# A change to a kernel

A Trainium2 kernel in raw Bass. Each change is traced through the code before it is run; then its result is given, and at the end why.

## The inputs

From the reference program:

~~~python
D_MODEL = 2048
BATCH = 1
SEQ = 256
DEPTH = 2
CHUNK = 64
N_MIXERS = 2
N_GDN_LAYERS = (DEPTH + 1) // 2
N_S5_LAYERS = DEPTH // 2
GDN_K_HEADS = 16
GDN_V_HEADS = 32
GDN_HEAD_K = 128
GDN_HEAD_V = 128
GDN_CONV = 4
GDN_KEY_DIM = GDN_K_HEADS * GDN_HEAD_K
GDN_VAL_DIM = GDN_V_HEADS * GDN_HEAD_V
GDN_CONV_DIM = 2 * GDN_KEY_DIM + GDN_VAL_DIM
GDN_PROJ_DIM = GDN_CONV_DIM + GDN_VAL_DIM + 2 * GDN_V_HEADS
S5_GROUP_CH = 16
S5_GROUPS = D_MODEL // S5_GROUP_CH
S5_STATE = 64
FF_DIM = 4 * D_MODEL
PLE_DIM = 256
NORM_EPS = 1e-6
L2_EPS = 1e-6
kernel_name = 'hybrid_gdn_s5_stream_encoder'
~~~

The reference program's inputs, by name, type and shape:

~~~text
x: float32 [1, 256, 2048]
p: float32 [2, 1, 256, 256]
norm_mix: float32 [2, 2048]
norm_mlp: float32 [2, 2048]
norm_ple: float32 [2, 2048]
norm_final: float32 [2048]
gdn_w_in: float32 [1, 2048, 12352]
gdn_conv_w: float32 [1, 4, 8192]
gdn_a_log: float32 [1, 32]
gdn_dt_bias: float32 [1, 32]
gdn_o_norm: float32 [1, 128]
gdn_w_out: float32 [1, 4096, 2048]
s5_w_in: float32 [1, 2048, 2048]
s5_lam_re: float32 [1, 128, 64]
s5_lam_im: float32 [1, 128, 64]
s5_log_step: float32 [1, 128]
s5_b_re: float32 [1, 128, 64, 16]
s5_b_im: float32 [1, 128, 64, 16]
s5_c_re: float32 [1, 128, 16, 64]
s5_c_im: float32 [1, 128, 16, 64]
s5_d: float32 [1, 2048]
s5_w_out: float32 [1, 2048, 4096]
mlp_w_up: float32 [2, 2048, 8192]
mlp_w_down: float32 [2, 8192, 2048]
ple_w_proj: float32 [2, 256, 2048]
ple_w_gate: float32 [2, 2048, 2048]
~~~

## The kernel

This version passes the check below. Parts that the changes do not touch are left out, as marked.

~~~python
import math
from contextlib import ExitStack
import concourse.bass as bass
from concourse import mybir
ALU = mybir.AluOpType
ACT = mybir.ActivationFunctionType
F32 = mybir.dt.float32
F32R = mybir.dt.float32r
def span(x, n):
    return slice(x, x + n) if isinstance(x, int) else bass.ds(x, n)
P = 128
NT = 256
# ... lines 13 to 15 left out
KH = 16
# ... lines 17 to 22 left out
V_MIX, V_MLP, V_PLE, V_FIN, V_D = 0, 32, 64, 96, 112
H_BETA, H_NGC, H_BHALF, H_BEXP, H_KD, H_COLS = 0, 4, 8, 12, 14, 16
# ... lines 25 to 39 left out
def trunk(nc, t, out):
    with ExitStack() as ctx:
        S = Sems(nc, ctx)
        def sb(name, shape, dt=F32, scope=ctx):
            return scope.enter_context(nc.sbuf_tensor(name, shape, dt))
        bank = [ctx.enter_context(nc.psum_tensor(f"bank{i}", [P, 512], F32)) for i in range(8)]
        acc = bank[0:2]
        A, B, C, Dk, E, F = bank[2:8]
# ... lines 48 to 67 left out
        ga = sb("ga", [P, 12, 64], F32, g4)
# ... lines 69 to 84 left out
        ident, ones = consts[:, 0:128], consts[:, 128:256]
# ... lines 86 to 89 left out
        def gs(name, shape, dt=F32):
            return sb(name, shape, dt, g1)
        masks = gs("masks", [P, 5, P])
        U, SAME, M16N, ML1, ML2 = (masks[:, i, :] for i in range(5))
        conv_w = gs("conv_w", [P, 4, 64])
        gt = gs("gt", [P, KH, H_COLS])
# ... lines 96 to 101 left out
        g0.close()
        pre = gs("pre", [P, 4, NT + 4])
        y = gs("y", [P, 4, NT])
        z = gs("z", [P, 2, NT])
# ... lines 106 to 118 stand in the diff
            return sb(name, shape, dt, g2)
        raw.append(ls("raw3", [P, KT * P]))
        h = ls("h", [P, KT, NT])
        sqb = ls("sqb", [P, 2, NT])
# ... lines 123 to 159 left out
        gc_dram = nc.dram_tensor("gc_scratch", (2, KH, 2 * P), F32, kind="Internal").ap()
# ... lines 161 to 194 left out
        def gc_rows(r):
            at = gc_dram[:, r, :] if isinstance(r, int) else gc_dram[:, span(r, 1), :].rearrange("b o q -> b (o q)")
# ... lines 197 to 208 left out
        def split_lo(eng, n, q, slot, par):
            eng.wait_ge(S("hi_ready"), 4 * n + q + 1)
            c = slice(q * QK * P, (q + 1) * QK * P)
            eng.tensor_tensor(w_lo[par][:, c], raw[slot][:, c], w_hi[par][:, c].bitcast(F32),
                              ALU.subtract).then_inc(S("lo_ready"), 1)
# ... lines 214 to 225 left out
        def half_copy(eng, n_end, tau, par, first=False, later=0):
            eng.wait_ge(S("weights_used"), 4 * n_end + later)
            if not first:
                eng.wait_ge(S("acc_freed"), tau - 1)
            eng.activation(half[:, par, :], acc[par][:, NT:2 * NT], ACT.Copy).then_inc(S("half_copied"), 1)
        def sum_halves(eng, tau, par, dst):
            eng.wait_ge(S("half_copied"), tau + 1)
            eng.tensor_tensor(dst, acc[par][:, 0:NT], half[:, par, :], ALU.add).then_inc(S("acc_freed"), 1)
# ... lines 234 to 240 left out
        def norm_hi(eng, tile, gain):
            eng.activation(act[:, span(tile, 1), 0:NT], h[:, span(tile, 1), :], ACT.Copy,
                           scale=vec[:, span(tile + gain, 1)]).then_inc(S("norm_hi"), 1)
        def norm_lo(eng, k, tile, gain):
            eng.wait_ge(S("norm_hi"), tile + (KT * k + 1))
            eng.scalar_tensor_tensor(act[:, span(tile, 1), NT:2 * NT], h[:, span(tile, 1), :], vec[:, span(tile + gain, 1)],
                                     act[:, span(tile, 1), 0:NT].bitcast(F32), ALU.mult, ALU.subtract).then_inc(S("act_ready"), 1)
# ... lines 248 to 306 left out
        def _(sp):
# ... lines 308 to 326 left out
            for c in range(2):
                n = GDN_CHUNKS - 2 + c
                col = 8192 + 256 * (KH - 1) + P * c
# ... lines 330 to 365 left out
            def sub_loads(name, i, j):
                n0 = plan[name][0]
                col = lambda step, off: span(i * step + off, P) if not isinstance(i, int) else slice(i * step + off, i * step + off + P)
# ... lines 369 to 382 left out
                if name[:3] == "ple":
                    if l or not isinstance(i, int) or j >= 2:
                        sp.wait_ge(S("projected"), i * 4 + (16 * l + j - 1))
                    sp.dma_start(wp[:, j % 2, :, :], w_pp_d[l][:, :, col(512, j * P)]).then_inc(S(f"wp_in{j % 2}"), 16)
# ... lines 387 to 425 left out
        def _(pe):
# ... lines 427 to 441 left out
            pe.transpose(F[:, P:P + 64], rows[0:64, 4, :], ident[0:64, 0:64]).then_inc(S("vectors_turned"), 1)
            pe.wait_ge(S("params_in"), 16 * N_PARAMS)
            pe.transpose(A[:, 0:P], rows[:, 0, :], ident).then_inc(S("vectors_turned"), 1)
# ... lines 445 to 464 left out
            def squared_lengths(r):
                pe.wait_ge(S("sq_ready"), r + 1)
                pe.matmul(Dk[:, :], ones, sq[:, :, :].rearrange("p m q -> p (m q)"), start=True, stop=True).then_inc(S("ssum"), 1)
            def key_products(r):
                pe.wait_ge(S("qkn_ready"), r + 1)
                for b in range(2):
                    mm = pe.matmul(F[:, b * P:(b + 1) * P], kq[:, 1, b, :], kq[:, 1, b, :], start=True, stop=True)
                mm.then_inc(S("kk_done"), 1)
            kq = qkn[:, :, :].rearrange("p (a b) q -> p a b q", a=2)
            for n in range(4):
                for q in range(QUARTERS):
# ... lines 476 to 478 left out
                    if n == 2 and q == 1:
                        pe.wait_ge(S("setup_vectors"), 8)
                        pe.transpose(F[0:64, 0:P], ga[:, 0, :], ident).then_inc(S("gc_turned"), 1)
                if n == 1:
# ... lines 483 to 485 left out
                    g_all = ga[:, 8, :]
# ... lines 487 to 493 left out
            def four(bk, lhs, rhs, name, turn_=False):
                for m in range(4):
                    if turn_:
                        mm = pe.transpose(bk[:, m * P:(m + 1) * P], lhs[:, m, :], ident)
# ... lines 498 to 522 stand in the diff
                    four(C, P4T, P4, "power_done")
                    w("o_normed")
# ... lines 525 to 562 stand in the diff
                    for b in range(2):
# ... lines 564 to 601 stand in the diff
                    for hd in range(2):
                        dst = B[:, hd * NT + P:hd * NT + 2 * P]
                        pe.matmul(dst, state[:, hd, :], qeT[:, hd, :], start=True, stop=False)
                        if hd == 0:
                            w("VN_ready", 2, 2)
                        mm = pe.matmul(dst, VN[:, 2 + hd, :], qkT[:, 2 + hd, :], start=False, stop=True)
                    mm.then_inc(S("chunk_done"), 1)
                elif s == 16:
                    w("osq_ready")
                    pe.matmul(E[:, :], ones, osq[:, :, :].rearrange("p m q -> p (m q)"), start=True, stop=True).then_inc(S("osum_done"), 1)
            def head(r, last):
                for s in range(24):
                    if s < 8 or not last:
# ... lines 615 to 617 left out
                    if s == 16 and not last:
                        squared_lengths(r + 1)
                    core(r, s)
                    if s == 21 and not last:
# ... lines 622 to 625 left out
            def turn_p(l):
                pe.wait_ge(S("p_in"), 16 * (l + 1))
                for e in range(2):
                    for b in range(2):
                        mm = pe.transpose(E[:, e * NT + b * P:e * NT + (b + 1) * P], pn[:, b, e * P:(e + 1) * P], ident)
# ... lines 631 to 665 left out
            def outputs(ct, i, j):
# ... lines 667 to 670 left out
                for a in range(4):
                    dst = (C, Dk)[j % 2][:, a * 64:(a + 1) * 64]
# ... lines 673 to 705 left out
            for name, (n0, t0, rounds, chunks, tiles) in plan.items():
# ... lines 707 to 726 left out
                def product_round(i):
                    for j in range(2 if name == "s5out" and isinstance(i, int) else 0, 4):
# ... lines 729 to 732 left out
                        for q in range(QUARTERS):
                            if name in norm_of and j == 0 and isinstance(i, int):
                                pe.wait_ge(S("act_ready"), 1 + KT * norm_of[name] + QK * (q + 1))
                            if name == "gout" and j == 0 and q == 0:
                                pe.wait_ge(S("mid_lo"), 1 + KH)
# ... lines 738 to 777 left out
        def _(se):
# ... lines 779 to 786 left out
            def A_(dst, src, f=ACT.Copy, **kw):
                return se.activation(dst, src, f, **kw)
# ... lines 789 to 797 left out
            for dst, src, name in params:
                se.dma_start(dst, src, allow_slow_non_contiguous=dst.shape[-1] == 1).then_inc(S(name), 16)
            se.wait_ge(S("vectors_turned"), 1)
            link(A_(cf[:, 0:2, :].rearrange("p a b -> p (a b)"), F[:, 0:P]))
            A_(cf[:, 2, :], F[:, P:P + 64], ACT.Exp).then_inc(S("vectors_ready"), 1)
# ... lines 803 to 809 left out
            A_(stat[:, 2:4], stat[:, 0:2], ACT.Sqrt, scale=1.0 / D, bias=eps[:, 0:1]).then_inc(S("x_squared"), 1)
            se.wait_ge(S("vectors_turned"), 2)
            A_(vec[:, :], A[:, 0:P]).then_inc(S("vectors_ready"), 1)
# ... lines 813 to 815 left out
            for kt in range(KT):
                se.wait_ge(S("x_turned"), kt // 2 + 1)
                A_(act[:, kt, 0:NT], (C, Dk, E, F)[kt // 2 % 4][:, (kt % 2) * NT:(kt % 2 + 1) * NT],
                   scale=vec[:, V_MIX + kt:V_MIX + kt + 1]).then_inc(S("x_hi"), 1)
# ... lines 820 to 824 left out
            A_(conv_w[:, :, :].rearrange("p a b -> p (a b)"), A[:, P:3 * P]).then_inc(S("vectors_ready"), 1)
            se.wait_ge(S("ba_done"), 1)
            A_(ba_out[:, :], A[:, :]).then_inc(S("ba_out"), 1)
# ... lines 828 to 833 left out
            A_(gv(0), v[:, :, 0, :], ACT.Exp, scale=-1.0).then_inc(S("setup_functions"), 1)
            se.wait_ge(S("setup_vectors"), 4)
            A_(ga[:, 5, :], ga[:, 4, :], ACT.Exp, scale=-1.0).then_inc(S("setup_functions"), 1)
            se.wait_ge(S("setup_vectors"), 5)
            A_(ga[:, 6, :], ga[:, 5, :], ACT.Ln).then_inc(S("setup_functions"), 1)
# ... lines 839 to 842 left out
            A_(cf[:, 12, :], cf[:, 10, :], ACT.Sin, scale=0.5).then_inc(S("setup_functions"), 1)
            A_(cf[:, 13, :], cf[:, 13, :], ACT.Sin).then_inc(S("setup_functions"), 1)
            for g in range(8):
                se.wait_ge(S("x_turned"), 8 + g + 1)
                se.wait_ge(S("x_squared"), 2)
                A_(h0[:, 2 * g:2 * g + 2, :].rearrange("p k n -> p (k n)"), (C, Dk, E, F)[g % 4][:, :]).then_inc(S("h0_ready"), 1)
            se.wait_ge(S("gc_done"), 1)
            A_(ga[:, 9, :], B[:, 0:64], ACT.Exp).then_inc(S("setup_functions"), 1)
            se.wait_ge(S("setup_vectors"), 8)
            A_(ga[:, 11, :], ga[:, 11, :], ACT.Exp).then_inc(S("setup_functions"), 1)
            def gate_tanh(n, par, src, ready, v_ready, first=False):
# ... lines 854 to 856 left out
                A_(tanh[:, par, :], src, ACT.Tanh, scale=0.5).then_inc(S("tanh_ready"), 1)
            fl = lambda a: a[:, :, :].rearrange("p m q -> p (m q)")
            def squares(r, gated):
                se.wait_ge(S("gated"), gated)
                A_(fl(sq), y[:, 0:2, :].rearrange("p a n -> p (a n)"), ACT.Square).then_inc(S("sq_ready"), 1)
            def inverse_lengths(r, o_too):
                se.wait_ge(S("ssum"), r + 1)
                A_(fl(rn), Dk[:, :], ACT.Ln, scale=0.25, bias=eps[:, 0:1]).then_inc(S("lengths_read"), 1)
# ... lines 865 to 867 left out
                A_(fl(rn), fl(rn), ACT.Exp, scale=-0.5).then_inc(S("qk_inverse"), 1)
                if o_too:
                    o_inverse(r - 1)
            def o_lengths(r):
                se.wait_ge(S("osum_done"), r + 1)
                A_(fl(orn), E[:, :], ACT.Ln, scale=1.0 / (128 * 128), bias=eps[:, 0:1]).then_inc(S("o_log"), 1)
            def o_inverse(r):
                se.wait_ge(S("o_log"), r + 2)
                A_(fl(orn), fl(orn), ACT.Exp, scale=-0.5).then_inc(S("o_inverse"), 1)
            def decays(r):
                if isinstance(r, int) and r == 0:
                    se.wait_ge(S("gc_saved"), 32)
                else:
                    se.wait_ge(S("gcr_in"), 16 * r)
                se.wait_ge(S("hs_ready"), r + 1)
                if not isinstance(r, int) or r:
                    se.wait_ge(S("qkT_ready"), r)
                    se.wait_ge(S("qeT_ready"), r)
                for m in range(4):
                    mm = A_(dec[:, m, :], gcr[:, m, :], ACT.Abs, bias=hs[:, H_NGC + m:H_NGC + m + 1])
                mm.then_inc(S("gc_distance"), 1)
                A_(fl(erow), gcr[:, 2:4, :].rearrange("p m q -> p (m q)"), ACT.Exp).then_inc(S("erow_ready"), 1)
                se.wait_ge(S("gc_distance"), r + 1)
                A_(fl(dec), fl(dec), ACT.Exp, scale=-1.0).then_inc(S("dec_ready"), 1)
            for n in range(3):
                half_copy(se, n + 1, n, n % 2, first=n < 2)
                if n == 0:
                    se.wait_ge(S("gc_turned"), 1)
                    A_(gcT[0:64, :], F[0:64, 0:P]).then_inc(S("gc_turned_out"), 1)
# ... lines 897 to 902 left out
                if n == 2:
                    inverse_lengths(0, False)
                    decays(0)
            se.wait_ge(S("h_saved"), 16)
# ... lines 907 to 962 stand in the diff
                    A_(fl(osq), B[:, :], ACT.Square).then_inc(S("osq_ready"), 1)
                elif s == 21:
                    w("oy_ready")
                    A_(mid[:, span(2 * r, 2), 0:NT] if not isinstance(r, int) else mid[:, 2 * r:2 * r + 2, 0:NT],
                       oy[:, :, :].rearrange("p (a m) q -> p a (m q)", a=2)).then_inc(S("mid_hi"), 1)
            def around(r, s, last):
                n = 6 * r
                if s == 0:
                    half_copy(se, n + 4, n + 3, 1)
                elif s == 1:
                    gate_tanh(n + 2, 0, y[:, 2, :], "conv_done", 4 * r + 3)
                elif s == 4:
                    half_copy(se, n + 5, n + 4, 0)
# ... lines 976 to 983 stand in the diff
                    return
                if s == 10:
                    gate_tanh(n + 5, 1, y[:, 0, :], "conv_done", 4 * r + 5)
# ... lines 987 to 995 stand in the diff
                elif s == 17:
                    gate_tanh(n + 7, 1, z[:, 1, :], "acc_freed", n + 8)
                elif s == 20:
                    half_copy(se, n + 9, n + 8, 0)
            def head(r, last):
                for s in range(24):
                    ahead = {17: (17, 18, 19), 18: (), 19: ()}
                    for s_ in ahead.get(s, (s,)):
                        if s_ >= 8 and last:
                            continue
                        c, q = s_ // 4, s_ % 4
                        m = 5 + c
                        if last and c == 1:
# ... lines 1009 to 1020 stand in the diff
                            o_inverse(r)
                        else:
                            inverse_lengths(r + 1, True)
# ... lines 1024 to 1036 left out
            def tile_post(name, i, j, tj):
                n0, t0, rounds, chunks, tiles = plan[name]
                tau = i * tiles + (t0 + tj)
                half_copy(se, i * 4 + (n0 + j + 1), tau, tj % 2, later=3 if name == "s5out" and isinstance(i, int) and j == 0 else 0)
# ... lines 1041 to 1044 left out
                elif name[:3] == "ple":
                    se.wait_ge(S("scaled"), i * 4 + (scaled_before[name] + j + 1))
                    A_(tanh[:, j % 2, :], summed[:, j % 2, :], ACT.Tanh, scale=0.5).then_inc(S("gate_tanh"), 1)
                elif name == "s5out" and j % 2:
                    se.wait_ge(S("acc_freed"), tau + 1)
                    A_(tanh[:, 1, :], summed[:, 1, :], ACT.Tanh, scale=0.5).then_inc(S("glu_tanh"), 1)
# ... lines 1051 to 1054 left out
            def unit_out(v):
# ... lines 1056 to 1058 left out
                A_(b_out[:, :], C[:, :]).then_inc(S("b_copied"), 1)
# ... lines 1060 to 1099 left out
            def gelu(step, ct, j):
                if step == 0:
# ... lines 1102 to 1104 left out
                    A_(gl[:, 0, :], (C, Dk)[j % 2][:, 0:NT], ACT.Square, scale=math.sqrt(0.044715)).then_inc(S("gelu_sq"), 1)
                elif step == 1:
                    se.wait_ge(S("gelu_arg"), ct + 1)
                    A_(gl[:, 0, :], gl[:, 1, :], ACT.Tanh, scale=math.sqrt(2 / math.pi)).then_inc(S("gelu_tanh"), 1)
            def s5_hi(ct, i, j):
                se.wait_ge(S("z_turned"), ct + 1)
                A_(mid[:, idx(ct), 0:NT].rearrange("p o (c t) -> p (o c) t", t=4), (E, F)[j % 2][:, 0:NT].rearrange("p (t c) -> p c t", t=4),
                   scale=0.5).then_inc(S("s5_hi"), 1)
# ... lines 1113 to 1130 left out
            for name, (n0, t0, rounds, chunks, tiles) in plan.items():
                last_phase = name == list(plan)[-1]
                if name[:3] == "ple":
                    l = int(name[3])
                    if l:
                        se.wait_ge(S("p_turned"), 2)
                        A_(pT[:, :, :].rearrange("p e n -> p (e n)"), E[:, :]).then_inc(S("pT_ready"), 1)
# ... lines 1138 to 1375 left out
        def _(ve):
# ... lines 1377 to 1383 left out
            TT, TS, STT = ve.tensor_tensor, ve.tensor_scalar, ve.scalar_tensor_tensor
            ve.wait_ge(S("lam_in"), 16 * LAM_PARAMS)
            ve.tensor_copy(rows[0:64, 4, :].rearrange("p (g q) -> p g q", g=2),
                           ls2[0:64, 0:2].unsqueeze(2).to_broadcast([64, 2, 64])).then_inc(S("steps_ready"), 1)
# ... lines 1388 to 1415 left out
            for kt in range(KT):
                ve.wait_ge(S("x_hi"), 2 * (kt // 2) + 2)
                STT(act[:, kt, NT:2 * NT], (C, Dk, E, F)[kt // 2 % 4][:, (kt % 2) * NT:(kt % 2 + 1) * NT],
                    vec[:, V_MIX + kt:V_MIX + kt + 1], act[:, kt, 0:NT].bitcast(F32), ALU.mult,
                    ALU.subtract).then_inc(S("act_ready0"), 1)
            ve.wait_ge(S("ba_out"), 1)
            TT(ba_hl[:, :, 1, :], ba_w.rearrange("p (k n) -> p k n", k=KT), ba_hl[:, :, 0, :].bitcast(F32),
               ALU.subtract).then_inc(S("ba_lo"), 1)
# ... lines 1424 to 1435 left out
            STT(ga[:, 4, :], ga[:, 3, :], -1.0, ga[:, 3, :], ALU.mult, ALU.max).then_inc(S("setup_vectors"), 1)
# ... lines 1437 to 1444 left out
            TS(ga[:, 5, :], ga[:, 5, :], 1.0, None, ALU.add).then_inc(S("setup_vectors"), 1)
# ... lines 1446 to 1449 left out
            link(STT(c_(8), c_(4), -1.0, c_(4), ALU.mult, ALU.max))
            link(TS(c_(8), c_(8), 1.0, None, ALU.is_lt))
            link(TT(c_(7), c_(7), c_(5), ALU.subtract))
# ... lines 1453 to 1456 left out
            link(STT(ga[:, 7, :], ga[:, 3, :], 0.0, ga[:, 6, :], ALU.max, ALU.add))
            STT(gv(8), gv(7), -1.0, abias[:, 2, :].unsqueeze(1).to_broadcast([P, 2, 32]), ALU.mult,
                ALU.mult).then_inc(S("setup_vectors"), 1)
            for q in range(QUARTERS):
                split_lo(ve, 2, q, 2, 0)
# ... lines 1462 to 1464 left out
            link(STT(c_(12), c_(12), -2.0, c_(13), ALU.mult, ALU.add))
# ... lines 1466 to 1477 left out
            link(TT(c_(8), c_(12), c_(1), ALU.mult))
            link(TT(c_(6), c_(6), c_(8), ALU.subtract))
            TT(s_(4), c_(6), c_(5), ALU.mult).then_inc(S("setup_vectors"), 1)
            ve.wait_ge(S("setup_functions"), 8)
# ... lines 1482 to 1488 stand in the diff
                for b in bs:
                    at = col + 2 * b if len(bs) == 2 else col
                    last = ve.tensor_copy(gt[:, :, at:at + 2], ga[:, i, 32 * b:32 * b + 32].rearrange("p (i h) -> p i h", h=2))
            link(last)
# ... lines 1493 to 1495 left out
            def gate(n, par, dst):
                ve.wait_ge(S("tanh_ready"), n + 1)
                STT(dst, tanh[:, par, :], 1.0, dst, ALU.add, ALU.mult).then_inc(S("gated"), 1)
            def take(n, j):
                sum_halves(ve, n, n % 2, pre[:, j, 3:NT + 3])
            def conv(hd, n, j):
                fi = 4 * hd + j
                tile = (hd, hd + 16, 2 * hd + 32, 2 * hd + 33)[j]
                at = span(tile, 1) if not isinstance(tile, int) else slice(tile, tile + 1)
                ve.tensor_copy(conv_f[:, j, :].unsqueeze(2), conv_w[:, :, at]).then_inc(S("taps_ready"), 1)
                ve.wait_ge(S("acc_freed"), n + 1)
                ve.wait_ge(S("taps_ready"), fi + 1)
                TS(y[:, j, :], pre[:, j, 0:NT], conv_f[:, j, 0:1], None, ALU.mult).then_inc(S("tap_added"), 1)
                for k in range(1, 4):
                    ve.wait_ge(S("tap_added"), 3 * fi + k)
                    ins = STT(y[:, j, :], pre[:, j, k:k + NT], conv_f[:, j, k:k + 1], y[:, j, :], ALU.mult, ALU.add)
                    ins.then_inc(S("tap_added" if k < 3 else "conv_done"), 1)
            def gate(n, par, dst):
                ve.wait_ge(S("tanh_ready"), n + 1)
                STT(dst, tanh[:, par, :], 1.0, dst, ALU.add, ALU.mult).then_inc(S("gated"), 1)
            fl = lambda a: a[:, :, :].rearrange("p m q -> p (m q)")
            def scalars(r):
                at = span(r, 1) if not isinstance(r, int) else slice(r, r + 1)
                ve.tensor_copy(hs[:, :].unsqueeze(1), gt[:, at, :]).then_inc(S("hs_ready"), 1)
            def unit_qk(r):
                ve.wait_ge(S("qk_inverse"), r + 1)
                STT(fl(qkn), y[:, 0:2, :].rearrange("p a n -> p (a n)"), 0.5, fl(rn), ALU.mult,
                    ALU.mult).then_inc(S("qkn_ready"), 1)
            def key_matrix(r):
# ... lines 1525 to 1527 left out
                for m in range(4):
                    b = m // 2
                    last = STT(Mp[:, m, :], F[:, b * P:(b + 1) * P], hs[:, H_BETA + m:H_BETA + m + 1], dec[:, m, :],
                               ALU.mult, ALU.mult)
# ... lines 1532 to 1537 stand in the diff
                conv(0, n, n)
                if n < 2:
                    for q in range(QUARTERS):
                        split_lo(ve, n + 3, q, (n + 3) % 3, (n + 3) % 2)
                    gate(n, n % 2, y[:, n, :])
                else:
                    unit_qk(0)
            ve.wait_ge(S("h_saved"), 16)
# ... lines 1546 to 1589 stand in the diff
                elif s == 19:
                    w("o_inverse")
                    TT(fl(oy), B[:, :], fl(orn), ALU.mult).then_inc(S("o_normed"), 1)
                    w("o_normed", 1, 2)
                    STT(fl(oy), fl(oy), onorm[:, 0:1], z[:, :, :].rearrange("p a n -> p (a n)"), ALU.mult,
                        ALU.mult).then_inc(S("oy_ready"), 1)
                elif s == 22:
                    w("mid_hi")
# ... lines 1598 to 1606 stand in the diff
                    conv(r, n + 3, 3)
                elif s == 6:
                    sum_halves(ve, n + 4, 0, z[:, 0, :])
                    gate(n + 3, 1, y[:, 3, :])
                elif s == 8:
                    if last:
                        sum_halves(ve, n + 5, 1, z[:, 1, :])
                    else:
                        take(n + 5, 0)
                elif s == 9:
                    gate(n + 4, 0, z[:, 0, :])
                    if last:
                        gate(n + 5, 1, z[:, 1, :])
                    else:
                        conv(r + 1, n + 5, 0)
                if last:
# ... lines 1623 to 1630 stand in the diff
                elif s == 14:
                    gate(n + 6, 0, y[:, 1, :])
                elif s == 16:
                    sum_halves(ve, n + 7, 1, z[:, 1, :])
                elif s == 18:
                    gate(n + 7, 1, z[:, 1, :])
                elif s == 20:
# ... lines 1638 to 1654 stand in the diff
            def times_rms(tau, a, count):
                ve.wait_ge(S("acc_freed"), tau + 1)
                TT(summed[:, a, :], summed[:, a, :], rms[:, :], ALU.mult).then_inc(S("scaled"), 1)
                ve.wait_ge(S("scaled"), count)
            def tile_post(name, i, j, tj):
# ... lines 1660 to 1662 left out
                if name[:2] == "up":
# ... lines 1664 to 1667 left out
                    STT(normed[:, a, :], summed[:, a, :], 0.0, summed[:, a, :], ALU.max, ALU.mult).then_inc(S("hidden"), 1)
                    ve.wait_ge(S("hidden_hi"), i * 4 + tile)
                    TT(mid[:, span(i * 4 + j, 1), NT:2 * NT], normed[:, a, :],
                       mid[:, span(i * 4 + j, 1), 0:NT].bitcast(F32), ALU.subtract).then_inc(S("hidden_lo"), 1)
                elif name[:3] == "ple":
# ... lines 1673 to 1678 left out
                    STT(normed[:, a, :], tanh[:, a, :], 1.0, (C, Dk)[a][:, 0:NT], ALU.add, ALU.mult).then_inc(S("proj_read"), 1)
                    ve.wait_ge(S("proj_read"), 1 + ct + 1)
                    hv = h[:, span(i * 4 + j, 1), :]
                    STT(hv, normed[:, a, :], 0.5, hv, ALU.mult, ALU.add).then_inc(S("h_updated"), 1)
                elif name == "s5out":
# ... lines 1684 to 1686 left out
                    if a:
# ... lines 1688 to 1690 left out
                        STT(normed[:, 0, :], tanh[:, 1, :], 1.0, summed[:, 0, :], ALU.add, ALU.mult).then_inc(S("glu_ready"), 1)
                        ve.wait_ge(S("glu_ready"), 1 + pair + 1)
                        hv = h[:, span(i * 2 + j // 2, 1), :]
                        STT(hv, normed[:, 0, :], 0.5, hv, ALU.mult, ALU.add).then_inc(S("h_updated"), 1)
# ... lines 1695 to 1705 left out
            def gelu(step, ct, j):
                if step == 0:
                    ve.wait_ge(S("gelu_sq"), ct + 1)
                    STT(gl[:, 1, :], gl[:, 0, :], 1.0, (C, Dk)[j % 2][:, 0:NT], ALU.add, ALU.mult).then_inc(S("gelu_arg"), 1)
                else:
# ... lines 1711 to 1713 left out
                    STT(z5[:, j % 2, :], gl[:, 0, :], 1.0, (C, Dk)[j % 2][:, 0:NT], ALU.add, ALU.mult).then_inc(S("z_ready"), 1)
            def s5_lo(ct, j):
                ve.wait_ge(S("s5_hi"), ct + 1)
                tok = lambda a: a.rearrange("p o (c t) -> p (o c) t", t=4)
                STT(tok(mid[:, idx(ct), NT:2 * NT]), (E, F)[j % 2][:, 0:NT].rearrange("p (t c) -> p c t", t=4), 0.5, tok(mid[:, idx(ct), 0:NT]).bitcast(F32), ALU.mult,
                    ALU.subtract).then_inc(S("s5_lo"), 1)
# ... lines 1720 to 1726 left out
            def s5_tile(i, j):
# ... lines 1728 to 1730 left out
                split = lambda q: split_lo(ve, ct + (n0 + 4), q, j, j % 2) if ahead(i, j, 2) else None
# ... lines 1732 to 1745 left out
                TT(st[:, :, 1, :], in_cos[:, :, 1, :], in_sin[:, :, 0, :], ALU.subtract).then_inc(S("st_ready"), 1)
                split(2)
                ve.wait_ge(S("st_ready"), ct + 1)
                for pr in range(4):
                    decay = s5v[:, 0, idx(ct * 4 + pr)].to_broadcast([P, 64])
                    for e in range(2):
                        last = ve.tensor_tensor_scan(st[:, pr, e, :], decay, st[:, pr, e, :], 0.0, ALU.mult, ALU.add)
                last.then_inc(S("scanned"), 1)
# ... lines 1754 to 1817 left out
def _constants():
    import numpy as np
    i = np.arange(P)
    row, col = i[:, None], i[None, :]
# ... lines 1822 to 1845 left out
~~~

## The check

Each version is built for the chip and then run in the instruction-level simulator with its race detector on. The run must end, and the outputs must be finite and agree with the reference within bounds. A version can fail by a data race, a semaphore race, a deadlock, NaN or inf, wrong values, a read of memory that it has not written, or a refusal by the build. The simulator fills memory that was never written with NaN and refuses most reads of bytes that still belong to an earlier tile.

## Change 1, to the kernel above

~~~diff
--- before.py
+++ after.py
@@ -106,13 +106,17 @@
         conv_f = gs("conv_f", [P, 4, 4])
         hs = gs("hs", [P, H_COLS])
         T = [gs(f"T{i}", [P, 4, P]) for i in range(4)]
-        qkn, qkT, dec, Mp, L1, L2, RT, Vb = (gs(n, [P, 4, P]) for n in ("qkn", "qkT", "dec", "Mp", "L1", "L2", "RT", "Vb"))
-        Kbe, kd, qeT, erow, state = (gs(n, [P, 2, P]) for n in ("Kbe", "kd", "qeT", "erow", "state"))
+        qkn, qkT, dec, Mp, L1, RT, Vb = (gs(n, [P, 4, P]) for n in ("qkn", "qkT", "dec", "Mp", "L1", "RT", "Vb"))
+        kd, qeT, erow, state = (gs(n, [P, 2, P]) for n in ("kd", "qeT", "erow", "state"))
         gcr = gs("gcr", [P, 4, P])
         g1.close()
+        half_cols = lambda t_, m, at: t_[:, m, :].rearrange("p (i h q) -> p i h q", i=2, h=2)[:, :, at, :]
+        first_half = lambda t_, m: half_cols(t_, m, 0)
+        second_half = lambda t_, m: half_cols(t_, m, 1)
+        packed = lambda t_, m: t_[:, :, :].rearrange("p m q -> p (m q)")[:, 64 * m:64 * m + 64]
         P2, P8, WT, osq, oy = (T[0],) * 5
         rn, Pm, P4, Dm = (T[1],) * 4
-        sq, PT, P4T, nW = (T[2],) * 4
+        sq, PT, P4T = (T[2],) * 3
         P2T, VN, orn = (T[3],) * 3
         g2 = ExitStack()
         def ls(name, shape, dt=F32):
@@ -498,25 +502,20 @@
                     else:
                         mm = pe.matmul(bk[:, m * P:(m + 1) * P], lhs[:, m, :], rhs[:, m, :], start=True, stop=True)
                 mm.then_inc(S(name), 1)
-            corner = lambda t_, m, cols: t_[:, :, :].rearrange("p m q -> p (m q)")[0:64, 64 * m:64 * m + cols]
             def core(r, s):
                 w = lambda name, k=1, o=1: pe.wait_ge(S(name), k * r + o)
                 if s == 0:
                     w("P_ready")
-                    four(A, Pm, None, "PT_turned", True)
+                    w("PT_ready")
+                    four(C, PT, Pm, "power_done")
                 elif s == 1:
-                    w("power_out", 4, 1)
-                    four(C, PT, Pm, "power_done")
-                    four(F, Pm, PT, "power_done")
-                elif s == 2:
-                    w("power_out", 4, 2)
+                    w("power_out", 3, 1)
                     w("RT_ready", 7, 1)
                     four(A, P2, RT, "R_done")
                     w("transposed_out", 2, 1)
                     four(C, P2T, P2, "power_done")
-                    four(F, P2, P2T, "power_done")
-                elif s == 3:
-                    w("power_out", 4, 3)
+                elif s == 2:
+                    w("power_out", 3, 2)
                     w("RT_ready", 7, 2)
                     four(A, P4, RT, "R_done")
                     w("transposed_out", 2, 2)
@@ -525,38 +524,35 @@
                     for b in range(2):
                         mm = pe.matmul(B[:, b * P:(b + 1) * P], kq[:, 1, b, :], kq[:, 0, b, :], start=True, stop=True)
                     mm.then_inc(S("qk_done"), 1)
-                elif s == 4:
-                    w("power_out", 4, 4)
+                elif s == 3:
+                    w("power_out", 3, 3)
                     w("RT_ready", 7, 3)
                     four(A, P8, RT, "R_done")
                     w("o_log")
-                    for b in range(2):
-                        mm = pe.transpose(E[:, b * P:(b + 1) * P], kq[:, 1, b, :], ident)
-                    mm.then_inc(S("kv_turned"), 1)
+                    pe.transpose(E[:, 0:P], kq[:, 1, 0, :], ident).then_inc(S("kv_turned"), 1)
+                elif s == 4:
+                    w("RT_ready", 7, 4)
+                    w("L_ready")
+                    four(A, L1, RT, "X_done")
                 elif s == 5:
-                    w("RT_ready", 7, 4)
-                    four(C, RT, None, "D_turned", True)
-                    w("L_ready", 2, 1)
-                    four(A, L1, RT, "X_done")
-                elif s == 6:
                     w("Dm_ready", 3, 1)
                     w("WT_ready", 3, 1)
                     four(C, Dm, WT, "R_done")
+                elif s == 6:
+                    w("RT_ready", 7, 5)
+                    for m in range(4):
+                        mm = pe.matmul(A[0:64, 64 * m:64 * m + 64], first_half(Mp, m), second_half(RT, m), start=True, stop=True)
+                    mm.then_inc(S("X_done"), 1)
                 elif s == 7:
-                    w("RT_ready", 7, 5)
-                    four(A, RT, None, "D_turned", True)
-                    w("L_ready", 2, 2)
-                    four(F, L2, RT, "X_done")
-                elif s == 8:
                     w("Dm_ready", 3, 2)
                     w("WT_ready", 3, 2)
-                    four(C, Dm, WT, "R_done")
-                elif s == 9:
+                    for m in range(4):
+                        mm = pe.matmul(C[0:64, 64 * m:64 * m + 64], first_half(Dm, m), packed(WT, m), start=True, stop=True)
+                    mm.then_inc(S("R_done"), 1)
+                elif s == 8:
                     w("RT_ready", 7, 6)
-                    four(A, RT, None, "D_turned", True)
                     for m in range(4):
-                        mm = pe.matmul(F[:, 64 * m:64 * m + 64], Mp[64:128, m, :], RT[64:128, m, 64:128],
-                                       start=True, stop=True)
+                        mm = pe.matmul(A[0:64, 64 * m:64 * m + 64], Mp[:, m, 0:64], RT[:, m, 64:128], start=True, stop=True)
                     mm.then_inc(S("X_done"), 1)
                     pe.wait_ge(S("gated"), 6 * r + 4)
                     w("lengths_read")
@@ -564,38 +560,34 @@
                         for hd in range(2):
                             mm = pe.transpose(Dk[:, (2 * b + hd) * P:(2 * b + hd + 1) * P], y[:, 2 + hd, b * P:(b + 1) * P], ident)
                     mm.then_inc(S("kv_turned"), 1)
-                elif s == 10:
+                elif s == 9:
                     w("Dm_ready", 3, 3)
                     w("WT_ready", 3, 3)
                     for m in range(4):
-                        mm = pe.matmul(C[:, 64 * m:64 * m + 64], corner(Dm, m, P), corner(WT, m, 64), start=True, stop=True)
+                        mm = pe.matmul(C[0:64, 64 * m:64 * m + 64], Dm[:, m, 0:64], packed(WT, m), start=True, stop=True)
                     mm.then_inc(S("R_done"), 1)
-                elif s == 11:
+                elif s == 10:
                     w("RT_ready", 7, 7)
-                    w("sides_ready", 5, 3)
+                    w("sides_ready", 3, 2)
                     for hd in range(2):
                         mm = pe.matmul(A[:, hd * P:(hd + 1) * P], RT[:, hd, :], Vb[:, hd, :], start=True, stop=True)
                     mm.then_inc(S("chunk_done"), 1)
-                    w("sides_ready", 5, 1)
-                    for hd in range(2):
-                        mm = pe.matmul(F[:, hd * P:(hd + 1) * P], Kbe[:, hd, :], RT[:, 2 + hd, :], start=True, stop=True)
-                    mm.then_inc(S("chunk_done"), 1)
-                elif s == 12:
+                elif s == 11:
                     w("VN_ready", 2, 1)
-                    w("sides_ready", 5, 2)
                     for hd in range(2):
                         mm = pe.matmul(C[:, hd * P:(hd + 1) * P], kd[:, hd, :], VN[:, hd, :], start=True, stop=True)
                     mm.then_inc(S("chunk_done"), 1)
                     w("qkT_ready")
                     for hd in range(2):
                         mm = pe.matmul(B[:, hd * NT:hd * NT + P], VN[:, hd, :], qkT[:, hd, :], start=True, stop=True)
+                elif s == 12:
+                    w("sides_ready", 3, 3)
+                    pe.matmul(F[:, 0:NT], kq[:, 1, 1, :], state[:, :, :].rearrange("p h v -> p (h v)"), start=True,
+                              stop=True).then_inc(S("chunk_done"), 1)
                 elif s == 13:
-                    w("sides_ready", 5, 5)
-                    w("sides_ready", 5, 4)
+                    w("Vb_less")
                     for hd in range(2):
-                        dst = A[:, (2 + hd) * P:(3 + hd) * P]
-                        pe.matmul(dst, RT[:, 2 + hd, :], Vb[:, 2 + hd, :], start=True, stop=False)
-                        mm = pe.matmul(dst, nW[:, hd, :], state[:, hd, :], start=False, stop=True)
+                        mm = pe.matmul(A[:, (2 + hd) * P:(3 + hd) * P], RT[:, 2 + hd, :], Vb[:, 2 + hd, :], start=True, stop=True)
                     mm.then_inc(S("chunk_done"), 1)
                 elif s == 14:
                     w("qeT_ready")
@@ -907,56 +899,47 @@
             def core(r, s):
                 w = lambda name, k=1, o=1: se.wait_ge(S(name), k * r + o)
                 col = lambda c: hs[:, c:c + 1]
-                corners = lambda t_: fl(t_)[0:64, 0:256]
+                by_half = lambda a: a[:, 0:NT].rearrange("p (m j q) -> p m j q", m=4, j=2)
                 if s == 0:
-                    w("PT_turned")
-                    A_(fl(PT), A[:, :]).then_inc(S("power_out"), 1)
+                    w("mid_lo")
+                    w("power_done", 3, 1)
+                    A_(fl(P2), C[:, :]).then_inc(S("power_out"), 1)
                 elif s == 1:
-                    w("mid_lo")
-                    w("power_done", 5, 1)
-                    A_(fl(P2), C[:, :]).then_inc(S("power_out"), 1)
+                    w("power_done", 3, 2)
+                    A_(fl(P4), C[:, :]).then_inc(S("power_out"), 1)
                 elif s == 2:
-                    w("power_done", 5, 3)
-                    A_(fl(P4), C[:, :]).then_inc(S("power_out"), 1)
+                    w("power_done", 3, 3)
+                    A_(fl(P8), C[:, :]).then_inc(S("power_out"), 1)
                 elif s == 3:
-                    w("power_done", 5, 5)
-                    A_(fl(P8), C[:, :]).then_inc(S("power_out"), 1)
-                elif s == 4:
                     w("kv_turned", 2, 1)
-                    for hd in range(2):
-                        mm = A_(Kbe[:, hd, :], E[:, P:2 * P], scale=col(H_BEXP + hd))
-                    mm.then_inc(S("sides_ready"), 1)
                     for hd in range(2):
                         mm = A_(kd[:, hd, :], E[:, 0:P], scale=col(H_KD + hd))
                     mm.then_inc(S("sides_ready"), 1)
-                elif s == 5:
-                    w("D_turned", 3, 1)
-                    A_(fl(Dm), C[:, :]).then_inc(S("Dm_ready"), 1)
+                elif s == 4:
                     w("X_done", 3, 1)
                     A_(fl(WT), A[:, :]).then_inc(S("WT_ready"), 1)
+                elif s == 6:
+                    w("X_done", 3, 2)
+                    for j in range(2):
+                        mm = A_(by_half(fl(WT))[64 * j:64 * j + 32, :, j, :], by_half(A)[32 * j:32 * j + 32, :, j, :])
+                    mm.then_inc(S("WT_ready"), 1)
                 elif s == 7:
-                    w("D_turned", 3, 2)
-                    A_(fl(Dm), A[:, :]).then_inc(S("Dm_ready"), 1)
-                    w("X_done", 3, 2)
-                    A_(fl(WT), F[:, :]).then_inc(S("WT_ready"), 1)
-                elif s == 9:
-                    w("D_turned", 3, 3)
-                    A_(corners(Dm).rearrange("p (m q) -> p m q", m=4),
-                       A[0:64, :].rearrange("p (m q) -> p m q", m=4)[:, :, 0:64]).then_inc(S("Dm_ready"), 1)
+                    w("R_done", 6, 5)
+                    for j in range(2):
+                        mm = A_(RT[64 * j:64 * j + 32, :, 64 * j + 32:64 * j + 64], by_half(C)[32 * j:32 * j + 32, :, j, :], scale=-1.0)
+                    mm.then_inc(S("RT_ready"), 1)
+                elif s == 8:
                     w("X_done", 3, 3)
-                    A_(corners(WT), F[0:64, 0:256]).then_inc(S("WT_ready"), 1)
-                elif s == 10:
+                    A_(fl(WT)[0:64, 0:NT], A[0:64, 0:NT]).then_inc(S("WT_ready"), 1)
                     w("kv_turned", 2, 2)
                     for m in range(4):
                         mm = A_(Vb[:, m, :], Dk[:, m * P:(m + 1) * P], scale=col(H_BHALF + m))
                     mm.then_inc(S("sides_ready"), 1)
+                elif s == 9:
                     w("R_done", 6, 6)
                     A_(RT[0:64, :, 64:128], C[0:64, 0:256].rearrange("p (m q) -> p m q", m=4), scale=-1.0).then_inc(S("RT_ready"), 1)
                 elif s == 11:
                     w("chunk_done", 5, 2)
-                    A_(fl(nW)[:, 0:256], F[:, 0:256], scale=-1.0).then_inc(S("sides_ready"), 1)
-                elif s == 12:
-                    w("chunk_done", 5, 3)
                     A_(fl(state), C[:, 0:256]).then_inc(S("sides_ready"), 1)
                 elif s == 14:
                     w("chunk_done", 5, 5)
@@ -976,8 +959,8 @@
                 elif s == 6:
                     gate_tanh(n + 3, 1, y[:, 3, :], "conv_done", 4 * r + 4)
                 elif s == 8:
+                    half_copy(se, n + 6, n + 5, 1)
                     gate_tanh(n + 4, 0, z[:, 0, :], "acc_freed", n + 5)
-                    half_copy(se, n + 6, n + 5, 1)
                     if last:
                         gate_tanh(n + 5, 1, z[:, 1, :], "acc_freed", n + 6)
                 if last:
@@ -987,9 +970,9 @@
                 elif s == 12:
                     half_copy(se, n + 7, n + 6, 0)
                 elif s == 13:
-                    decays(r + 1)
                     gate_tanh(n + 6, 0, y[:, 1, :], "conv_done", 4 * r + 6)
                 elif s == 15:
+                    decays(r + 1)
                     squares(r + 1, n + 7)
                 elif s == 16:
                     half_copy(se, n + 8, n + 7, 1)
@@ -1009,12 +992,8 @@
                             split_hi(se, GDN_CHUNKS, q, 0, landed_before(GDN_CHUNKS), par=0)
                         else:
                             split_hi(se, 6 * r + m, q, m % 3, 2 * r + m // 3 + 1, par=m % 2)
-                    if s in (0, 4, 12, 16, 20):
-                        around(r, s, last)
-                        core(r, s)
-                    else:
-                        core(r, s)
-                        around(r, s, last)
+                    around(r, s, last)
+                    core(r, s)
                     if s == 17:
                         if last:
                             o_lengths(r)
@@ -1482,7 +1461,7 @@
             link(ve.tensor_copy(ga[:, 0, :], B[:, 0:64]))
             TS(ga[:, 1, :], ga[:, 0, :], -1.0, None, ALU.mult)
             TT(ga[:, 11, :], B[:, 64:128], ga[:, 0, :], ALU.subtract).then_inc(S("setup_vectors"), 1)
-            TT(ga[:, 10, :], ga[:, 2, :], ga[:, 9, :], ALU.mult)
+            STT(ga[:, 10, :], ga[:, 2, :], -1.0, ga[:, 9, :], ALU.mult, ALU.mult)
             link(TS(ga[:, 4, :], ga[:, 2, :], 0.5, None, ALU.mult))
             ve.wait_ge(S("setup_functions"), 9)
             for col, i, bs in ((H_BETA, 2, (0, 1)), (H_NGC, 1, (0, 1)), (H_BHALF, 4, (0, 1)), (H_BEXP, 10, (1,)), (H_KD, 11, (0,))):
@@ -1532,6 +1511,8 @@
                 last.then_inc(S("M_ready"), 1)
                 ve.wait_ge(S("M_ready"), r + 1)
                 TT(Pm[:, :, :], Mp[:, :, :], M16N.unsqueeze(1).to_broadcast([P, 4, P]), ALU.mult).then_inc(S("P_ready"), 1)
+                ve.wait_ge(S("P_ready"), r + 1)
+                ve.transpose(fl(PT), fl(Pm)).then_inc(S("PT_ready"), 1)
             scalars(0)
             for n in range(3):
                 take(n, n)
@@ -1546,44 +1527,52 @@
             key_matrix(0)
             def core(r, s):
                 w = lambda name, k=1, o=1: ve.wait_ge(S(name), k * r + o)
-                if s == 0:
-                    w("power_out", 4, 1)
-                    TT(RT[:, :, :], PT[:, :, :],
-                       ident.unsqueeze(1).to_broadcast([P, 4, P]), ALU.add).then_inc(S("RT_ready"), 1)
-                elif s == 1:
-                    w("power_done", 5, 2)
-                    ve.tensor_copy(fl(P2T), F[:, :]).then_inc(S("transposed_out"), 1)
-                    TT(L1[:, :, :], Mp[:, :, :], ML1.unsqueeze(1).to_broadcast([P, 4, P]), ALU.mult).then_inc(S("L_ready"), 1)
-                elif s in (2, 3, 4):
-                    i = s - 1
+                def add_to_R(i):
                     w("R_done", 6, i)
                     w("RT_ready", 7, i)
                     TT(fl(RT), A[:, :], fl(RT), ALU.add).then_inc(S("RT_ready"), 1)
-                    if s == 2:
-                        w("power_done", 5, 4)
-                        ve.tensor_copy(fl(P4T), F[:, :]).then_inc(S("transposed_out"), 1)
-                    if s == 3:
-                        TT(L2[:, :, :], Mp[:, :, :], ML2.unsqueeze(1).to_broadcast([P, 4, P]), ALU.mult).then_inc(S("L_ready"), 1)
-                elif s in (6, 8):
-                    i = 4 if s == 6 else 5
-                    w("R_done", 6, i)
-                    w("RT_ready", 7, i)
-                    TT(fl(RT), fl(RT), C[:, :], ALU.subtract).then_inc(S("RT_ready"), 1)
-                elif s == 7:
-                    w("erow_ready")
-                    w("qkn_ready")
-                    TT(qeT[:, :, :], qkn[:, 1:2, :].to_broadcast([P, 2, P]), erow[:, :, :], ALU.mult).then_inc(S("qeT_ready"), 1)
-                elif s == 9:
+                if s == 0:
+                    w("power_done", 3, 1)
+                    ve.transpose(fl(P2T), C[:, :]).then_inc(S("transposed_out"), 1)
+                elif s == 1:
+                    add_to_R(1)
+                    w("power_done", 3, 2)
+                    ve.transpose(fl(P4T), C[:, :]).then_inc(S("transposed_out"), 1)
+                elif s == 2:
+                    TT(L1[:, :, :], Mp[:, :, :], ML1.unsqueeze(1).to_broadcast([P, 4, P]), ALU.mult).then_inc(S("L_ready"), 1)
+                    add_to_R(2)
+                elif s == 3:
                     w("qk_done")
                     qk = B[:, 0:256].rearrange("p (b q) -> p b q", b=2).unsqueeze(2).to_broadcast([P, 2, 2, P])
                     bh = lambda a: a[:, :, :].rearrange("p (b h) q -> p b h q", b=2)
                     TT(bh(qkT), bh(dec), qk, ALU.mult).then_inc(S("qk_decay"), 1)
-                elif s == 10:
+                    w("erow_ready")
+                    w("qkn_ready")
+                    TT(qeT[:, :, :], qkn[:, 1:2, :].to_broadcast([P, 2, P]), erow[:, :, :], ALU.mult).then_inc(S("qeT_ready"), 1)
                     w("qk_decay")
                     TT(qkT[:, :, :], qkT[:, :, :], U.unsqueeze(1).to_broadcast([P, 4, P]), ALU.mult).then_inc(S("qkT_ready"), 1)
-                elif s == 11:
+                    add_to_R(3)
+                    w("RT_ready", 7, 4)
+                    ve.transpose(fl(Dm), fl(RT)).then_inc(S("Dm_ready"), 1)
+                elif s == 5:
+                    w("R_done", 6, 4)
+                    w("RT_ready", 7, 4)
+                    TT(fl(RT), fl(RT), C[:, :], ALU.subtract).then_inc(S("RT_ready"), 1)
+                    w("RT_ready", 7, 5)
+                    ve.transpose(fl(Dm), fl(RT)).then_inc(S("Dm_ready"), 1)
+                elif s == 7:
+                    w("RT_ready", 7, 6)
+                    ve.transpose(Dm[32:64, :, 0:32], RT[0:32, :, 32:64]).then_inc(S("Dm_ready"), 1)
+                elif s == 10:
                     w("chunk_done", 5, 1)
                     ve.tensor_copy(fl(VN)[:, 0:256], A[:, 0:256]).then_inc(S("VN_ready"), 1)
+                elif s == 12:
+                    w("chunk_done", 5, 3)
+                    w("sides_ready", 3, 2)
+                    for hd in range(2):
+                        last_ = STT(Vb[:, 2 + hd, :], F[:, hd * P:(hd + 1) * P], hs[:, H_BEXP + hd:H_BEXP + hd + 1],
+                                    Vb[:, 2 + hd, :], ALU.mult, ALU.add)
+                    last_.then_inc(S("Vb_less"), 1)
                 elif s == 13:
                     w("chunk_done", 5, 4)
                     ve.tensor_copy(fl(VN)[:, 256:512], A[:, 256:512]).then_inc(S("VN_ready"), 1)
@@ -1598,9 +1587,12 @@
                     at = span(2 * r, 2) if not isinstance(r, int) else slice(2 * r, 2 * r + 2)
                     TT(mid[:, at, NT:2 * NT], oy[:, :, :].rearrange("p (a m) q -> p a (m q)", a=2),
                        mid[:, at, 0:NT].bitcast(F32), ALU.subtract).then_inc(S("mid_lo"), 1)
-            def around(r, s, last):
+            def before(r, s, last):
                 n = 6 * r
-                if s == 1:
+                if s == 0:
+                    ve.wait_ge(S("PT_ready"), r + 1)
+                    TT(RT[:, :, :], PT[:, :, :], ident.unsqueeze(1).to_broadcast([P, 4, P]), ALU.add).then_inc(S("RT_ready"), 1)
+                elif s == 1:
                     gate(n + 2, 0, y[:, 2, :])
                     take(n + 3, 3)
                 elif s == 4:
@@ -1623,8 +1615,6 @@
                     return
                 if s == 11:
                     gate(n + 5, 1, y[:, 0, :])
-                    ve.wait_ge(S("sides_ready"), 5 * r + 3)
-                    scalars(r + 1)
                 elif s == 12:
                     take(n + 6, 1)
                     conv(r + 1, n + 6, 1)
@@ -1638,17 +1628,28 @@
                     take(n + 8, 2)
                 elif s == 21:
                     key_matrix(r + 1)
+            def after(r, s):
+                if s == 12:
+                    ve.wait_ge(S("Vb_less"), r + 1)
+                    ve.wait_ge(S("sides_ready"), 3 * r + 3)
+                    scalars(r + 1)
                 elif s == 22:
-                    conv(r + 1, n + 8, 2)
+                    conv(r + 1, 6 * r + 8, 2)
             def head(r, last):
                 for s in range(24):
-                    if s < 8 or not last:
-                        m = 5 + s // 4
-                        split_lo(ve, 6 * r + m, s % 4, 0 if last and m == 6 else m % 3, m % 2)
+                    split = s < 8 or not last
+                    m = 5 + s // 4
+                    quarter = lambda: split_lo(ve, 6 * r + m, s % 4, 0 if last and m == 6 else m % 3, m % 2)
+                    if split and s != 12:
+                        quarter()
                     if s == 19 and not last:
                         unit_qk(r + 1)
+                    before(r, s, last)
                     core(r, s)
-                    around(r, s, last)
+                    if not last:
+                        after(r, s)
+                    if split and s == 12:
+                        quarter()
             with ve.Fori(0, KH - 1) as r:
                 head(r, False)
             head(KH - 1, True)
~~~

### Trace

1. The diff, in order.
   - Allocation: `L2`, `Kbe`, `nW` go; views `first_half`, `second_half`, `packed` come.
   - PE s0 to s3: the PE transpose for PT and the F-bank products for P2T, P4T go; `power_done` falls from 5 to 3 a round.
   - PE s4 to s9: `L2`, `D_turned` and the corner products go; 64-column products land in A and C.
   - PE s10 to s13: `Kbe` and `nW` products go; K2·state lands in F; `Vb_less` gates s13; `sides_ready` falls to 3.
   - ScalarE: P2, P4, P8 from C; WT and RT blocks with partition shifts; `decays` moves s13→s15; `around` always precedes `core`.
   - `ga[:, 10, :]` is negated.
   - VectorE: `PT_ready`; `ve.transpose` makes PT, P2T, P4T, Dm; `before`/`after` replace `around`; `scalars(r + 1)` moves to s12; the s12 split comes last.

2. Space: names only disappear, so no sum is needed. `half_cols` views a tile's block as "(i h q)" with 2·2·32 = 128 columns, correct.

3. `RT_ready` in round r: `before` s0 gives 7r+1, `add_to_R(1..3)` give 2, 3, 4, VectorE s5 gives 5, ScalarE s7 gives 6, ScalarE s9 gives 7. For r=0, 7, 15 the PE waits 7r+1 to 7r+7 match. `R_done` has six (s1, s2, s3, s5, s7, s9), `X_done` three, `WT_ready` three, `Dm_ready` three (s3, s5, s7). `chunk_done`: s10, s11, s12, s13, and the end of the s14 block, five. `sides_ready`: kd, Vb, state, three. Every count fits.

4. Is `ve.transpose` on [128, 512] valid as a full transpose? By the Trainium skill's VectorE page the engine transposes only 32×32 blocks. Pm is masked by `M16N`, and its powers stay within 16-blocks on the mask's evident meaning, so every nonzero lies in a diagonal 32-block, whose transpose stays in place. Dm at s3 and s5 is likewise taken while RT is 16- and then 32-block diagonal. At s7 `Dm[32:64, :, 0:32]` receives RT[0:32, :, 32:64] turned, the only off-diagonal block that s9's first 64 columns need. Values hold.

5. The 32→64 merge: `first_half(Mp, m)` is 128×64, `second_half(RT, m)` 128×64, output A[0:64, 64m:64m+64]. RT is 32-block diagonal, so the j-th diagonal 32×32 output contracts only over rows 64j+32 to 64j+63. ScalarE copies rows 32j to WT rows 64j: starts 0→0 and 32→64. Other WT rows keep finite s4 values; in s7 the diagonal outputs use rows 64j to 64j+31 only, which were written. At s9 WT rows 64:128 are old, but Dm[64:128, :, 0:64] is zero. No NaN arises.

6. Does the state change compute the same? F = K2·state has rows by token. `H_BEXP` is now negative, so `Vb + F·bexp` subtracts before RT is applied. `STT` reads one PSUM and one SBUF tensor. F is next written by `key_products` after s13's `Vb_less` wait. `qkn` is rewritten at s19, after VectorE has met `chunk_done` 5r+3. `hs` is replaced after `Vb_less` and `sides_ready` 3r+3, which covers the last ScalarE readers. Closed.

7. Do T aliases hold? P8 replaces P2 after `power_done` 3r+3; P4 replaces Pm after `power_done` 3r+2; Dm replaces P4 after `R_done` 6r+3; P4T replaces PT after `power_done` 3r+2, and VectorE's own read of PT is covered by its wait for `RT_ready` 7r+1 in `add_to_R(1)`. PT replaces sq after the `ssum` → `qk_inverse` → `unit_qk` chain. Sound.

8. Can the new order deadlock? ScalarE s8: `half_copy` needs 4(n+6) quarters, reached by PE's quarter in s7, before its core; the gate needs `acc_freed` n+5 from VectorE s6. VectorE s12: `take(n+6)` needs ScalarE s12, behind s11's `chunk_done` 5r+2 from PE s11; its core needs PE s12, whose quarter belongs to a chunk split by s11. The split moved to the end of s12 is for the next chunk. No cycle appears in the printed lines.

9. Bank writes: PE s1 rewrites C after `power_out` 3r+1 and `transposed_out` 2r+1; s2 after both second counts; s5 after ScalarE's P8 copy precedes WT on its queue; s7 after VectorE s5; s9 after ScalarE s7; s11 after `RT_ready` 7r+7; s0 of the next round after `sides_ready` 3r+3. A at s4, s6, s8, s10, s13 is gated likewise. PE never meets a reader.

10. Are the two readers of C kept apart? ScalarE s0: `w("power_done", 3, 1)`, then `A_(fl(P2), C[:, :])`. VectorE s0: `w("power_done", 3, 1)`, then `ve.transpose(fl(P2T), C[:, :])`. Both release at 3r+1: at r=0 on value 1, at r=7 on 22, at r=15 on 46. Both read bank C, all 512 columns and 128 partitions. ScalarE also waits `mid_lo` and a `half_copy`; VectorE waits `PT_ready`. Neither waits for `power_out` or `transposed_out` of the other. The removed code read C on ScalarE and F on VectorE, so the pair is new.

11. s1 repeats it: `A_(fl(P4), C[:, :])` and `ve.transpose(fl(P4T), C[:, :])` both wait `power_done` 3r+2. Does being two reads excuse it? The Trainium skill's PSUM page says that ScalarE and VectorE on one bank and quadrant at once raise a collision, reads against reads included, with wrong data for the readers. Elsewhere the code separates such reads: in setup VectorE waits `S("x_hi"), 2 * (kt // 2) + 2`, so for kt=0 it waits for 2, both ScalarE reads of that bank, though its own operand needs only 1.

12. Weighed: counts, values, aliases and waits close. The unordered double read of bank C stands in every round, at s0 and s1; both engines are released by one increment, so overlap is likely already at r=0. The doubt is whether the detector counts two reads as a bank conflict. The forecast is a PSUM bank conflict on C, between the P2 copy and the P2T transpose.

Verdict before the run: it fails with a data race (chance of passing: 31 in 100).

### Result

The version was refused by the build.

~~~text
AssertionError: matmul: the stationary operand (lhsT) lowers to [[512, 128], [64, 2], [1, 32]], which must be a [K, M] pattern with exactly one free dimension (got 3 dims including the partition dim); slice or rearrange lhsT so its free dims merge (the compiler back end: "RHS AP can only have one free dimension")
  line 429, in trunk: @block.tensor
  line 616, in _: head(r, False)
  line 612, in head: core(r, s)
  line 544, in core: mm = pe.matmul(A[0:64, 64 * m:64 * m + 64], first_half(Mp, m), second_half(RT, m), start=True, stop=True)
~~~

## Trying a fix

The build refuses the s6 product. `first_half(Mp, m)` keeps columns 0 to 31 and 64 to 95 of a 128-column block, so it lowers to `[[512, 128], [64, 2], [1, 32]]`: two free dimensions, step 64 count 2 and step 1 count 32. The gap of 32 columns prevents a merge, and a stationary operand may have only one. The change introduced that view, and s7 repeats the slip with `first_half(Dm, m)`. This repair supplies contiguous stationary columns and keeps the 64-column products. Taking all 128 columns puts the wanted rows at 64j, not 32j, so both ScalarE copies must read there; the extra rows are never read. Behind this stands the fault of steps 10 and 11: two engines read C at once. VectorE needs `power_out` 3r+1 and 3r+2 before its transposes.

~~~diff
--- before.py
+++ after.py
@@ -542,5 +542,5 @@
                     w("RT_ready", 7, 5)
                     for m in range(4):
-                        mm = pe.matmul(A[0:64, 64 * m:64 * m + 64], first_half(Mp, m), second_half(RT, m), start=True, stop=True)
+                        mm = pe.matmul(A[:, 64 * m:64 * m + 64], Mp[:, m, :], second_half(RT, m), start=True, stop=True)
                     mm.then_inc(S("X_done"), 1)
                 elif s == 7:
@@ -548,5 +548,5 @@
                     w("WT_ready", 3, 2)
                     for m in range(4):
-                        mm = pe.matmul(C[0:64, 64 * m:64 * m + 64], first_half(Dm, m), packed(WT, m), start=True, stop=True)
+                        mm = pe.matmul(C[:, 64 * m:64 * m + 64], Dm[:, m, :], packed(WT, m), start=True, stop=True)
                     mm.then_inc(S("R_done"), 1)
                 elif s == 8:
@@ -922,10 +922,10 @@
                     w("X_done", 3, 2)
                     for j in range(2):
-                        mm = A_(by_half(fl(WT))[64 * j:64 * j + 32, :, j, :], by_half(A)[32 * j:32 * j + 32, :, j, :])
+                        mm = A_(by_half(fl(WT))[64 * j:64 * j + 32, :, j, :], by_half(A)[64 * j:64 * j + 32, :, j, :])
                     mm.then_inc(S("WT_ready"), 1)
                 elif s == 7:
                     w("R_done", 6, 5)
                     for j in range(2):
-                        mm = A_(RT[64 * j:64 * j + 32, :, 64 * j + 32:64 * j + 64], by_half(C)[32 * j:32 * j + 32, :, j, :], scale=-1.0)
+                        mm = A_(RT[64 * j:64 * j + 32, :, 64 * j + 32:64 * j + 64], by_half(C)[64 * j:64 * j + 32, :, j, :], scale=-1.0)
                     mm.then_inc(S("RT_ready"), 1)
                 elif s == 8:
@@ -1534,8 +1534,10 @@
                 if s == 0:
                     w("power_done", 3, 1)
+                    w("power_out", 3, 1)
                     ve.transpose(fl(P2T), C[:, :]).then_inc(S("transposed_out"), 1)
                 elif s == 1:
                     add_to_R(1)
                     w("power_done", 3, 2)
+                    w("power_out", 3, 2)
                     ve.transpose(fl(P4T), C[:, :]).then_inc(S("transposed_out"), 1)
                 elif s == 2:
~~~

Both stationary operands now have one free dimension, and rows 64j to 64j+31 hold the same blocks as before. No count or space total changes. The added waits order the two readers of C; ScalarE needs nothing later from VectorE at s0 or s1, so no cycle appears. What remains is a second refusal, of the two-dimensional moving view `second_half` against a flat output or of a `ve.transpose` form, or an alias hidden until now. A pass is somewhat likelier than not. Chance of passing: 66 in 100.

The patched version passed the check.

The run confirms that both full-width stationary operands build and that the moved rows give right values in the simulator; it was not run on a chip. The `power_out` waits passed but were not tested alone: they order the reads of C and give up their overlap. The forecast's "ScalarE needs nothing later from VectorE at s0 or s1" is false: its s1 copy needs `transposed_out` 2r+1, through PE. That makes no cycle. The patch cures the refusal.

## Why change 1 failed

The rule that decides comes from the message: the free dims of a stationary operand must merge into one. The removed code kept it everywhere that the change touched, with whole blocks such as `L2[:, m, :]` and runs such as `Kbe[:, hd, :]`. The moving operand is not bound so: `second_half(RT, m)` has two free dims in the patched version and built.

On a chip. The build refuses this version, so no program exists and nothing reaches a chip.

The trace in hindsight. Step 5 went wrong. It took `first_half(Mp, m)` as "128×64", checked contraction, output rows and old WT contents, and assumed that any 64-column view may be the stationary operand. Step 2 had counted "2·2·32 = 128 columns" and called the view correct without writing out its steps. The contrast with the removed operands was printed; the rule itself is in the message.

Step 5's claim that `Dm[64:128, :, 0:64]` is zero holds, because RT is only 32-block diagonal when Dm is taken at s5.

Steps 10 and 11 named a second fault: ScalarE and VectorE both read bank C after the same `power_done` count. The lines do stand so in the failing version, and the Trainium skill's PSUM page counts reads against reads as a collision. Step 12 forecast that conflict as the failure, but the build refused the version first, so the detector never ran on it. In the patched version VectorE still reads C, but only after `power_out`; no run shows whether the check would have flagged the unordered pair.

To carry over. When a change passes a new strided view as a matmul's stationary operand, write out its [step, count] pairs and check that the free dims merge into one; the moving operand in the patched version was allowed two.
